# A change to a kernel

A Trainium2 kernel in raw Bass. Each change is traced through the code before it is run; then its result is given, and at the end why.

## The inputs

From the reference program:

~~~python
D_MODEL = 2048
BATCH = 1
SEQ = 256
DEPTH = 1
EPS = 1e-6
HEAD_DIM = 128
GLA_HEADS = 4
GLA_DK = 64
GLA_DV = 128
GLA_GATE_RANK = 16
GLA_TAU = 16.0
GLA_CHUNK = 64
DIL_HEADS = 12
DIL_PATTERNS = ((128, 1), (512, 4), (2048, 16))
ROPE_THETA = 500000.0
ROPE_DIM = HEAD_DIM // 4
MASK_VALUE = -1e30
PEER_HEADS = 8
PEER_NKEYS = 128
PEER_NEXPERTS = PEER_NKEYS * PEER_NKEYS
PEER_QDIM = 256
PEER_TOPK = 16
PEER_TOKEN_BLOCK = 128
GLA_QK_W = GLA_HEADS * GLA_DK
GLA_V_W = GLA_HEADS * GLA_DV
DIL_W = DIL_HEADS * HEAD_DIM
MIX_W = GLA_V_W + DIL_W
IN_SPLITS = (GLA_QK_W, GLA_QK_W, GLA_V_W, GLA_GATE_RANK, GLA_GATE_RANK, GLA_V_W, DIL_W, DIL_W, DIL_W)
IN_W = sum(IN_SPLITS)
MEM_LEN = 256
MIX_W_2 = D_MODEL
LRU_W = MIX_W_2 // 4
LRU_BLOCKS = 4
LRU_CONV = 4
LRU_C = 8.0
ML_W = 3 * MIX_W_2 // 8
ML_HEADS = 4
ML_DH = ML_W // ML_HEADS
ML_QKV_BLOCK = 4
ML_CONV = 4
ML_CHUNK = 128
MO_W = MIX_W_2 - LRU_W - ML_W
MO_HEADS = 6
MO_DH = MO_W // MO_HEADS
MOBA_BLOCK = 256
XA_DH = 128
def setup_inputs(seed=0):
    out = dict(first_inputs(seed))
    for name, value in second_inputs(seed + 1).items():
        if name != "x":
            out[name + "_2"] = value
    return out
def setup_inputs(seed=0):
    import zlib
    import numpy as np
    out = dict(_drawn_inputs(seed))
    spreads = {}
    factors = {'gla_bias_f': 2.737,
     'gla_out_g': 3.418,
     'q_norm_g': 5.546,
     'k_norm_g': 5.154,
     'mix_norm_g_2': 2.759,
     'lru_conv_b_2': 2.798,
     'lru_ba_2': 23.104,
     'lru_bx_2': 8.0,
     'ml_conv_b_2': 5.744,
     'ml_bi_2': 64.0,
     'ml_norm_g_2': 8.0,
     'xa_norm_g_2': 8.0,
     'mem_norm_g_2': 8.0,
     'final_norm_g_2': 7.48}
    for name, (base, spread) in spreads.items():
        noise = np.random.default_rng([zlib.crc32(name.encode()), seed]).standard_normal(out[name].shape)
        drawn = base * np.exp(spread * noise) if base else spread * noise
        out[name] = jnp.asarray(drawn.astype(out[name].dtype))
    for name, factor in factors.items():
        out[name] = (out[name] * factor).astype(out[name].dtype)
    return out
~~~

## The kernel

This version passes the check below. Parts that the changes do not touch are left out, as marked.

~~~python
import math
from contextlib import ExitStack
import numpy as np
import concourse.bass as bass
from concourse import mybir
F32 = mybir.dt.float32
F32R = mybir.dt.float32r
U32 = mybir.dt.uint32
I32 = mybir.dt.int32
ALU = mybir.AluOpType
ACT = mybir.ActivationFunctionType
AX = mybir.AxisListType
P = 128
D = 2048
T = 256
NT = T // P
KC = D // P
# ... lines 18 to 20 left out
GLA_H, GLA_DK, GLA_DV, GLA_RANK, GLA_CHUNK, GLA_TAU = 4, 64, 128, 16, 64, 16.0
# ... lines 22 to 25 left out
PEER_H, PEER_K, PEER_TOP = 8, 128, 16
# ... lines 27 to 64 left out
    b = np.stack([np.where(dist >= 0, -np.float32(s) * dist, NEG) for s in slopes])
    return np.ascontiguousarray(b.reshape(MO_H, NT, P, T).transpose(2, 0, 1, 3), dtype=np.float32).reshape(P, -1)
def pack(parts):
    at, n = {}, 0
    for name, a in parts.items():
        at[name] = (n, a.shape[1])
        n += a.shape[1]
    return np.ascontiguousarray(np.concatenate(list(parts.values()), axis=1)), at
def shaped(ap, *dims):
    if len(dims) == 1:
        return ap
    names = "abcd"[:len(dims)]
    return ap.rearrange(f"p ({' '.join(names)}) -> p {' '.join(names)}", **dict(zip(names, dims)))
GATE_M = 72
class Area:
    def __init__(self, *aps):
        self.aps = list(aps)
        self.used = [0] * len(aps)
    def take(self, *dims, parts=P):
        n = int(np.prod(dims))
        for i, ap in enumerate(self.aps):
            if self.used[i] + n <= ap.shape[1]:
                at = self.used[i]
                self.used[i] += n
                return shaped(ap[0:parts, at:at + n], *dims)
        raise ValueError(f"no room for {dims}")
class Chain:
    def __init__(self, eng, sem, count=0):
        self.eng, self.sem, self.count = eng, sem, count
    def __call__(self, ins):
        self.count += 1
        ins.then_inc(self.sem, 1)
        self.eng.wait_ge(self.sem, self.count)
class Program:
    def __init__(self, nc, ctx, ins, out, where):
        self.nc, self.ctx, self.ins, self.out, self.where = nc, ctx, ins, out, where
        self.chunks = self.used = self.groups = 0
        self.slot_free = [None] * SLOTS
        self.bank_free = [None] * 8
        self.out_count = {False: 0, True: 0}
        n_const = ins["consts"].shape[1]
        self.ring = self.sb("ring", NSLOT * SLOT)
        self.ring_r = self.rounded("ring_r", NSLOT * SLOT)
        self.x = self.sb("x_res", NT * D)
        self.act_t = self.sb("act_t", KC * T)
# ... lines 110 to 115 stand in the diff
        self.const = self.sb("const", n_const)
        self.sums = self.sb("sums", NT * 4 + 2)
        self.work = self.sb("work", 6144)
        self.work_r = self.rounded("work_r", 6144)
        self.banks = [ctx.enter_context(nc.psum_tensor(f"bank{i}", [P, 512], F32)) for i in range(8)]
        self.x3 = shaped(self.x[:, :], NT, D)
        self.act3 = shaped(self.act_t[:, :], KC, T)
        self.mix3 = shaped(self.mix_t[:, :], KC, T)
        self.slots = shaped(self.ring[:, :], NSLOT, SLOT)
        self.slots_r = shaped(self.ring_r[:, :], NSLOT, SLOT)
        self.pieces = shaped(self.ring[:, :], 2 * SLOTS, DEEP * 512)
        self.pieces_r = shaped(self.ring_r[:, :], 2 * SLOTS, DEEP * 512)
        self.sums3 = shaped(self.sums[:, 0:NT * 4], NT, 4)
        self.squared, self.square_count = self.lasting_sem("squared"), 0
        self.stage_sems = []
        self.loaded = [self.lasting_sem(f"slot{i}_loaded") for i in range(SLOTS)]
        self.weights_high = self.lasting_sem("weights_high")
# ... lines 133 to 138 stand in the diff
    def rounded(self, name, n):
        return self.nc.alloc_sbuf_tensor_at(name, [P, n], F32R, offset=self.nc.sbuf_base - 4 * n)
    def lasting_sem(self, name):
        return self.ctx.enter_context(self.nc.semaphore(name))
    def sem(self, name):
        self.stage_sems.append(self.nc.alloc_semaphore(name=name))
        return self.stage_sems[-1]
    def recycle(self):
        nums = sorted(s.num for s in self.stage_sems)
        starts = [n for n in nums if n - 1 not in nums]
        with self.nc.Block() as block:
            @block.gpsimd
            def _(pool):
                for a in starts:
                    b = a
                    while b in nums:
                        b += 1
                    pool.sem_clear(range(a, b))
        for s in self.stage_sems:
            self.nc.release_semaphore(s)
        self.stage_sems = []
    def load_sqrt(self, act):
        at = NT * 4
        act.activation(self.sums[:, at:at + 1], self.c("ones")[:, 0:1], ACT.Sqrt)
    def c(self, name, *dims):
        at, n = self.where[name]
        return shaped(self.const[:, at:at + n], *(dims or (n,)))
DEEP = 2
SLOTS = 16 // DEEP
PER_TICK = 4 // DEEP
AHEAD = 3
class Job:
    def __init__(self, w, kind, dest, act, m=P, keep=None, add=False, deep=None):
        self.w, self.kind, self.dest, self.act, self.m, self.add = w, kind, dest, act, m, add
        self.keep = keep or m
        self.blocks, _, _, self.cols = w.shape
        self.groups = self.cols // m if kind == "feat" else NT
# ... lines 176 to 181 stand in the diff
        return [(self, b, s) for b in range(self.blocks) for s in range(self.chunks)]
    def in_pairs(self):
        return [(self, b + e, s) for b in range(0, self.blocks, 2) for s in range(self.chunks) for e in range(2)]
class Chunk:
    def __init__(self, job, b, s):
        self.job, self.b, self.s = job, b, s
        self.opening, self.completing = s == 0, s == job.chunks - 1
        self.needs = []
class Stream:
    def __init__(self, k, order, banks=range(8), late_banks=None):
        self.k, self.chunks, self.taken, self.started = k, [], {}, 0
        open_blocks, turn = {}, 0
        for job, b, s in order:
            c = Chunk(job, b, s)
            c.n, c.slot = k.chunks, k.chunks % SLOTS
            c.load_wait = k.slot_free[c.slot]
            k.chunks += 1
            key = (id(job), b)
            if c.opening:
                pool = late_banks[key] if late_banks and key in late_banks else \
                    [banks[(turn + g) % len(banks)] for g in range(job.groups)]
                turn += job.groups
# ... lines 204 to 215 stand in the diff
                k.slot_free[c.slot] = (k.slot_used, k.used)
            self.chunks.append(c)
    def out(self, job, b):
        return self.taken[(id(job), b)]
    def at(self, job, b, s=0):
        return next(p for p, c in enumerate(self.chunks) if c.job is job and c.b == b and c.s == s)
    def load(self, sp, p):
        c = self.chunks[p]
        if c.load_wait is not None:
            sp.wait_ge(*c.load_wait)
        src = c.job.w[0] if c.job.kind == "fold" else c.job.w[c.b]
        deep = c.job.deep
        at = deep * (c.b * c.job.chunks + c.s if c.job.kind == "fold" else c.s)
        dst = shaped(self.k.pieces[:, c.slot, 0:deep * c.job.cols], deep, c.job.cols)
        sp.dma_start(dst, src[:, at:at + deep, :]).then_inc(self.k.loaded[c.slot], 16)
        self.started = p + 1
    def start(self, sp):
        for p in range(min(SLOTS, len(self.chunks))):
            self.load(sp, p)
class Beside:
    def __init__(self):
        self.load, self.scalar, self.vector, self.tensor, self.pool = [], [], [], [], []
    def runner(self, eng, programs):
        tasks = [[0, program(eng)] for program in programs]
        def at(tick):
            for task in tasks:
                while task[0] <= tick:
                    task[0] = next(task[1], math.inf)
        def rest(tick):
            while any(task[0] < math.inf for task in tasks):
                at(tick)
                tick += 1
# ... lines 248 to 253 stand in the diff
    plain = lambda ap: ap.bitcast(F32)
    def high(c):
        return k.pieces_r[:, SLOTS + c.slot, 0:c.job.deep * c.job.cols]
    def low(c):
        return k.pieces_r[:, c.slot, 0:c.job.deep * c.job.cols]
    def raw(c):
        return k.pieces[:, c.slot, 0:c.job.deep * c.job.cols]
    def parts_at(p):
        per_chunk = max(1, chunks[0].job.deep // 4)
        if chunks[0].job.deep < 4:
            return range(p // PER_TICK, p // PER_TICK + 1) if p % PER_TICK == 0 and p // PER_TICK < len(splits) else range(0)
        return range(len(splits))[p * per_chunk:(p + 1) * per_chunk]
    def split_high(act, n):
        src, hi, lo = splits[n]
        act.activation(hi, src, ACT.Copy).then_inc(act_high, 1)
    def split_low(dve, n):
        src, hi, lo = splits[n]
        dve.wait_ge(act_high, n + 1)
        dve.tensor_tensor(lo, src, plain(hi), ALU.subtract).then_inc(act_low, 1)
    def take_out(eng, c):
# ... lines 274 to 285 stand in the diff
            k.square_count += 1
            act.activation(junk[:, g, c.b, :], c.job.dest(c.b, g), ACT.Square, accum_out=k.sums3[:, g, c.b:c.b + 1]).then_inc(k.squared, 1)
    def taken_at(p):
        last = p - AHEAD * PER_TICK + PER_TICK - 1
        return [chunks[last]] if 0 <= last < len(chunks) and chunks[last].completing else []
    def at_tick(at, p):
        if p % PER_TICK == 0:
            at(p // PER_TICK)
    with nc.Block() as block:
        @block.sync
        def _(sp):
            at, rest = beside.runner(sp, beside.load)
            for p in range(len(chunks)):
                at_tick(at, p - AHEAD * PER_TICK)
                if p >= stream.started:
                    stream.load(sp, p)
            rest(len(chunks) // PER_TICK - AHEAD)
            if upcoming is not None:
                upcoming.start(sp)
        if beside.pool:
            @block.gpsimd
            def _(pool):
                at, rest = beside.runner(pool, beside.pool)
                rest(0)
        @block.scalar
        def _(act):
            at, rest = beside.runner(act, beside.scalar)
            for p in range(len(chunks) + AHEAD * PER_TICK):
                at_tick(at, p - AHEAD * PER_TICK)
                if p == len(chunks) and chunks[-1].job.add:
                    k.load_sqrt(act)
# ... lines 317 to 325 stand in the diff
                    act.wait_ge(k.loaded[c.slot], 16 * (c.n // SLOTS + 1))
                    act.activation(high(c), raw(c), ACT.Copy).then_inc(k.weights_high, 1)
                for n in parts_at(p)[1:]:
                    split_high(act, n)
            rest(len(chunks) // PER_TICK)
        @block.vector
        def _(dve):
            at, rest = beside.runner(dve, beside.vector)
            for p in range(len(chunks) + AHEAD * PER_TICK):
                at_tick(at, p - AHEAD * PER_TICK)
# ... lines 336 to 342 stand in the diff
                if p < len(chunks):
                    c = chunks[p]
                    dve.wait_ge(k.weights_high, c.n + 1)
                    dve.tensor_tensor(low(c), raw(c), plain(high(c)), ALU.subtract).then_inc(k.weights_low, 1)
                for n in parts_at(p)[1:]:
                    split_low(dve, n)
            rest(len(chunks) // PER_TICK)
        @block.tensor
        def _(pe):
            at, rest = beside.runner(pe, beside.tensor)
            for p, c in enumerate(chunks):
                at_tick(at, p)
                job = c.job
                for need in c.needs:
                    pe.wait_ge(*need)
                pe.wait_ge(k.weights_low, c.n + 1)
                a_hi, a_lo = job.act(c.s, job.deep)
                w_hi, w_lo = shaped(high(c), job.deep, job.cols), shaped(low(c), job.deep, job.cols)
                for q in range(job.deep):
                    if q % 4 == 0 and q // 4 < len(parts_at(p)):
                        pe.wait_ge(act_low, parts_at(p)[q // 4] + 1)
                    for g, i in enumerate(c.banks):
# ... lines 365 to 379 stand in the diff
                            m.then_inc(k.slot_used, 1)
            rest(len(chunks) // PER_TICK)
def normalise(k, name, src3, gain, dst3, load=None, upcoming=None, late=None, summed=False):
    nc = k.nc
    xs = shaped(k.mix_t[:, :], NT, D)
    area = Area(k.work[:, :])
    ms, sd, rstd = area.take(NT), area.take(NT), area.take(NT)
    squared, meaned, rooted = k.sem(name + "_squared"), k.sem(name + "_meaned"), k.sem(name + "_rooted")
    inverted, scaled, turned = k.sem(name + "_inverted"), k.sem(name + "_scaled"), k.sem(name + "_turned")
    own_squared, scaled_act = k.sem(name + "_own_squared"), k.sem(name + "_scaled_act")
    out_act, out_dve, arrived = k.sem(name + "_out_act"), k.sem(name + "_out_dve"), k.sem(name + "_arrived")
    half = lambda e: slice(e * D // 2, (e + 1) * D // 2)
    with nc.Block() as block:
        @block.sync
        def _(sp):
            if load is not None:
                load(sp, arrived)
            if upcoming is not None:
                upcoming.start(sp)
            if late is not None:
                late(sp)
        @block.scalar
        def _(act):
            if load is not None:
                act.wait_ge(arrived, 32)
                k.load_sqrt(act)
            if not summed:
                act.activation(xs[:, 0, :], src3[:, 0, :], ACT.Square, accum_out=ms[:, 0:1]).then_inc(squared, 1)
            act.wait_ge(meaned, 1)
            act.activation(sd[:, :], rstd[:, :], ACT.Sqrt).then_inc(rooted, 1)
            act.wait_ge(inverted, 1)
            for e in range(2):
                act.activation(xs[:, 0, half(e)], src3[:, 0, half(e)], ACT.Copy, scale=ms[:, 0:1]).then_inc(scaled_act, 1)
            for kc in range(0, KC, 2):
                act.wait_ge(turned, kc + 1)
                act.activation(dst3[:, kc, :], k.banks[kc % 8][:, 0:T], ACT.Copy, scale=gain[:, kc:kc + 1]) \
                   .then_inc(out_act, 1)
        @block.vector
        def _(dve):
            if load is not None:
# ... lines 420 to 434 left out
            for kc in range(1, KC, 2):
                dve.wait_ge(turned, kc + 1)
                dve.tensor_scalar(dst3[:, kc, :], k.banks[kc % 8][:, 0:T], gain[:, kc:kc + 1], None, ALU.mult) \
                   .then_inc(out_dve, 1)
        @block.tensor
        def _(pe):
            if load is not None:
                pe.wait_ge(arrived, 32)
            for kc in range(KC):
                if kc % (KC // 2) == 0:
                    pe.wait_ge(scaled_act, kc // (KC // 2) + 1)
                    pe.wait_ge(scaled, kc // (KC // 2) + 1)
                if kc >= 8:
                    pe.wait_ge(out_dve if kc % 2 else out_act, (kc - 8) // 2 + 1)
                for t in range(NT):
                    ins = pe.transpose(k.banks[kc % 8][:, t * P:(t + 1) * P], xs[:, t, kc * P:(kc + 1) * P],
                                       k.c("ident"))
                ins.then_inc(turned, 1)
def gla(k, name="gla", upcoming=None):
# ... lines 454 to 456 left out
    area = Area(k.act_t[:, :], k.work[:, :], k.mix_t[:, 4 * T:])
    up = area.take(512, parts=32)
# ... lines 459 to 462 left out
    keep = area.take(2, NT, GLA_H, P)
# ... lines 464 to 470 left out
    S = lambda n: k.sem(f"{name}_{n}")
# ... lines 472 to 479 left out
    B = k.banks
# ... lines 481 to 488 left out
    with nc.Block() as block:
        @block.sync
        def _(sp):
# ... lines 492 to 494 left out
            if upcoming is not None:
                upcoming.start(sp)
        @block.gpsimd
        def _(pool):
            pool.memset(keep[:, :, :, :], 0.0).then_inc(cleared, 1)
        @block.tensor
        def _(pe):
# ... lines 502 to 517 left out
            for d in range(2):
                for r in range(2):
                    for s in range(3):
                        c = s if d == 0 else 3 - s
                        for e in range(2):
                            hh = 2 * r + e
                            rows = slice(64 * (c % 2), 64 * (c % 2) + 64)
                            bank, col = inc_at(d, r, s)
                            m = pe.matmul(B[bank][64 * e:64 * e + 64, col:col + P],
# ... lines 527 to 529 left out
            for src, done, turned, out in ((q_in, q_done, q_turned, q_out), (k_in, k_done, k_turned, k_out)):
                pe.wait_ge(done, 2)
                for d in range(2):
                    if src is k_in:
                        pe.wait_ge(q_out, d + 1)
                    for r in range(2):
                        for t in range(NT):
                            m = pe.transpose(B[3 + d][:, r * T + t * P:r * T + (t + 1) * P],
                                             src[:, t, d * 256 + r * P:d * 256 + (r + 1) * P], k.c("ident"))
                    m.then_inc(turned, 1)
            pe.wait_ge(k_out, 2)
            for d in range(2):
                for e in range(2):
                    rows = slice(64 * e, 64 * e + 64)
# ... lines 544 to 551 left out
            for e in range(2):
                rows = slice(64 * e, 64 * e + 64)
                for t in range(NT):
                    for r in range(2):
                        hh = 2 * r + e
                        for d in range(2):
                            pe.matmul(o_at(t, hh), keep[:, d, e, 2 * t + r, :], h3[:, t, H_VA + hh * P:H_VA + (hh + 1) * P],
# ... lines 559 to 573 left out
        def _(act):
# ... lines 575 to 589 left out
            for d in range(2):
                act.wait_ge(q_turned, d + 1)
                act.activation(q_t[:, d, :, :].rearrange("p a b -> p (a b)"), B[3 + d][:, :], ACT.Copy).then_inc(q_out, 1)
            for d in range(2):
                act.wait_ge(k_turned, d + 1)
                act.activation(k_t[:, d, :, :].rearrange("p a b -> p (a b)"), B[3 + d][:, :], ACT.Copy).then_inc(k_out, 1)
# ... lines 596 to 604 left out
            for t in range(NT):
                act.wait_ge(y_turned, t + 1)
                act.activation(k.mix3[:, 0:4, t * P:(t + 1) * P], shaped(B[3 + t][:, :], 4, P), ACT.Copy).then_inc(y_out, 1)
        @block.vector
        def _(dve):
# ... lines 610 to 638 left out
            for s in range(3):
                for d in range(2):
                    for r in range(2):
                        bank, col = inc_at(d, r, s)
                        inc = B[bank][:, col:col + P]
# ... lines 644 to 654 left out
            for d in range(2):
                for e in range(2):
                    dve.wait_ge(scores, 2 * d + e + 1)
                    dve.copy_predicated(keep[:, d, e, :, :].rearrange("p a b -> p (a b)"),
# ... lines 659 to 673 left out
def attend(k, name, heads, q_t, k_t, v, bias, scale, out_t, area, gate=None, load=None, loads=0, upcoming=None):
    nc, B = k.nc, k.banks
# ... lines 676 to 680 left out
    S = lambda n: k.sem(f"{name}_{n}")
    scored, biased, topped, exped, divided, turned, taken, mixed, stored, arrived, inverted = (S(n) for n in (
        "scored", "biased", "topped", "exped", "divided", "turned", "taken", "mixed", "stored", "arrived", "inverted"))
    with nc.Block() as block:
        @block.sync
        def _(sp):
            if load is not None:
                load(sp, arrived)
            if upcoming is not None:
                upcoming.start(sp)
        @block.tensor
        def _(pe):
            for i in range(heads + 3):
# ... lines 694 to 699 left out
                if 2 <= i <= heads + 1:
                    h = i - 2
                    pe.wait_ge(divided, 2 * h + 2)
                    if h >= 2:
                        pe.wait_ge(taken, h - 1)
# ... lines 705 to 709 left out
                if i >= 3:
                    h = i - 3
                    pe.wait_ge(taken, h + 1)
# ... lines 713 to 718 left out
        def _(dve):
            if load is not None:
                dve.wait_ge(arrived, 16 * loads)
            for i in range(heads + 3):
                if i < heads:
# ... lines 724 to 727 left out
                    if bias is None:
# ... lines 729 to 742 left out
                if i >= 3:
                    h = i - 3
                    dve.wait_ge(mixed, h + 1)
                    if gate is None:
# ... lines 747 to 750 left out
        def _(act):
            for i in range(heads + 2):
# ... lines 753 to 759 left out
                if i >= 2:
# ... lines 761 to 764 left out
                    act.activation(pt_sb[:, h % 2, :, :].rearrange("p a b -> p (a b)"), B[2 + h % 2][:, :], ACT.Copy) \
                       .then_inc(taken, 1)
def rotate_beside(k, beside, qk_out, first, name="dil"):
# ... lines 768 to 791 left out
    def rotate(dve, half, t):
# ... lines 793 to 796 left out
        hs = slice(half * DIL_H, (half + 1) * DIL_H)
# ... lines 798 to 813 left out
    def vector(dve):
        yield first + 1
        sums(dve, 0)
        yield first + 5
        sums(dve, 1)
        yield first + 9
        rotate(dve, 0, 0)
        yield first + 13
        rotate(dve, 0, 1)
        yield first + 17
        rotate(dve, 1, 0)
        yield first + 21
        rotate(dve, 1, 1)
    def scalar(act):
        yield first + 9
# ... lines 829 to 833 left out
def dilated_turn(k, name="dil_turn", upcoming=None):
    nc, B = k.nc, k.banks
# ... lines 836 to 841 left out
    def dst(n):
        return turned_t[:, n * 2 * T:(n + 1) * 2 * T]
    with nc.Block() as block:
        @block.sync
        def _(sp):
            if upcoming is not None:
                upcoming.start(sp)
        @block.scalar
        def _(act):
            for n in range(0, NT * NH // BT, 2):
                act.wait_ge(turned, n + 1)
                act.activation(dst(n), B[n % 8][:, :], ACT.Copy).then_inc(taken_a, 1)
# ... lines 854 to 863 left out
        def _(dve):
            for n in range(1, NT * NH // BT, 2):
                dve.wait_ge(turned, n + 1)
                dve.tensor_copy(dst(n), B[n % 8][:, :]).then_inc(taken_d, 1)
SELECT_AT = (1, 2, 3, 4, 5, 6)
GATE_AT = 8
def load_query(sp, k, head, loaded):
    w = k.ins["w_query"][head] if head < PEER_H else k.ins["xa_wkv"][head - PEER_H]
    sp.dma_start(shaped(k.h[:, (head % 2) * 4096:(head % 2 + 1) * 4096], KC, 2 * PEER_K), w) \
      .then_inc(loaded[head % 2], 16)
def peer(k, query_in, keys_in, gain_in, name="peer"):
    nc, ins, B = k.nc, k.ins, k.banks
    UNITS, K, DEPTH = NT * PEER_H, PEER_TOP, 4
    wq = shaped(k.h[:, 0:8192], 2, KC, 2 * PEER_K)
# ... lines 878 to 880 left out
    xn = shaped(k.mix_t[:, :], NT, D)
# ... lines 882 to 884 left out
    TURNS = KC // 2
    slots = shaped(k.ring[:, :], DEPTH, 2, D)
    mem = shaped(k.h[:, 8192:12288], NT, D)
    act_rows = shaped(k.act_t[:, :], NT, D)
# ... lines 889 to 898 left out
    pair = area.take(2, K)
# ... lines 900 to 911 left out
    S = lambda n: k.sem(f"{name}_{n}")
# ... lines 913 to 919 left out
    with nc.Block() as block:
# ... lines 921 to 932 left out
        def _(pe):
            def query(head, p, parts, of_memory=False):
                bank = B[4 + p]
                if parts[0] == 0:
# ... lines 937 to 940 left out
                for part in parts:
                    for i in (2 * part, 2 * part + 1):
                        f, kc = divmod(i, KC)
                        if of_memory and p == 1:
                            a, w = k.act3[:, kc, f * P:(f + 1) * P], wq[:, p, kc, :]
                        else:
                            a, w = wq[:, p, kc, f * PEER_K:(f + 1) * PEER_K], k.act3[:, kc, :]
                        m = pe.matmul(bank[:, f * T:(f + 1) * T], a, w, start=kc == 0, stop=kc == KC - 1)
                if parts[-1] == KC - 1:
# ... lines 950 to 959 left out
            def first_tokens(f, t, bank):
                for kc in range(KC):
                    m = pe.matmul(bank, wq[:, 0, kc, f * PEER_K:(f + 1) * PEER_K], k.act3[:, kc, t * P:(t + 1) * P],
                                  start=kc == 0, stop=kc == KC - 1)
# ... lines 964 to 967 left out
            def add_row(n, j):
                d = n * K + j
                first, last = n % PEER_H == 0 and j == 0, n % PEER_H == PEER_H - 1 and j == K - 1
                if first and n:
                    pe.wait_ge(acc_out, 4)
                pe.wait_ge(diag_ready, d + 1)
                for c in range(4):
                    m = pe.matmul(B[c][:, :], diag[:, d % 2, :], slots[:, d % DEPTH, 1, c * 512:(c + 1) * 512], start=first, stop=last)
# ... lines 976 to 999 left out
            query(1, 1, range(KC))
            pe.wait_ge(staged_done, 1)
            score(1, 1)
            query(2, 0, range(KC))
# ... lines 1004 to 1016 left out
        def _(act):
            flat = lambda a: a.rearrange("p a b -> p (a b)")
            step = Chain(act, act_own)
            def take_query(head, p):
                act.wait_ge(query_done, head + 1)
                act.activation(flat(q_t[:, p, :, :]), B[4 + p][:, :], ACT.Copy).then_inc(query_out, 1)
            def stage(n, p):
                if n >= 2:
                    act.wait_ge(selected, n - 1)
                if n < PEER_H:
                    act.wait_ge(scored, n + 1)
                    act.activation(flat(staged[:, p, :, :]), B[6 + p][:, 0:256], ACT.Copy).then_inc(staged_done, 1)
                    act.activation(later[:, n, :], B[6 + p][:, 256:512], ACT.Copy).then_inc(stored, 1)
# ... lines 1030 to 1032 left out
                act.activation(flat(staged[:, p, :, :]), later[:, n - PEER_H, :], ACT.Copy).then_inc(staged_done, 1)
# ... lines 1034 to 1036 left out
            def weigh(n, j):
# ... lines 1038 to 1042 left out
                step(act.activation(coef[:, p, j:j + 1], gelu[:, p, j:j + 1], ACT.Copy, scale=gates[:, p, j:j + 1]))
                if d >= 2:
                    act.wait_ge(added, d - 1)
                act.activation(diag[:, d % 2, :], k.c("ident"), ACT.Copy, scale=coef[:, p, j:j + 1]).then_inc(diag_ready, 1)
            def take_memory(piece):
                head = KV0 + piece
                act.wait_ge(query_done, head + 1)
                if piece % 2 == 0:
                    dst, src = mem_k[:, piece // 2 * 512:(piece // 2 + 1) * 512], B[4][:, :]
                else:
                    dst, src = mem_v[:, :, piece // 2 * 256:(piece // 2 + 1) * 256], shaped(B[5][:, :], NT, 256)
                act.activation(dst, src, ACT.Copy).then_inc(query_out, 1)
            for f in range(2):
                act.wait_ge(first_query, f + 1)
                act.activation(q_t[:, 0, f, 0:P], B[4 + f][:, 0:P], ACT.Copy).then_inc(first_out, 1)
            for c in range(2):
                act.wait_ge(first_scored, c + 1)
                act.activation(staged[:, 0, c, :], B[6 + c][:, 0:PEER_K], ACT.Copy).then_inc(staged_done if c else first_staged, 1)
            act.wait_ge(query_done, 1)
            act.activation(q_t[:, 0, :, P:2 * P], shaped(B[0][:, 0:2 * P], 2, P), ACT.Copy).then_inc(query_out, 1)
            act.wait_ge(scored, 1)
            act.activation(later[:, 0, :], B[1][:, 0:2 * PEER_K], ACT.Copy).then_inc(stored, 1)
# ... lines 1065 to 1067 left out
            for n in range(UNITS):
# ... lines 1069 to 1071 left out
                for j in range(K):
# ... lines 1073 to 1082 left out
                    if n == PEER_H + 1 and j % 2 == 1:
                        g = j // 2
                        act.wait_ge(mem_turned, g + 1)
                        for e in range(2):
                            kc = 2 * g + e
                            m = act.activation(k.act3[:, kc, :], B[4 + g % 4][:, e * T:(e + 1) * T], ACT.Copy,
                                               scale=k.c("mem_g")[:, kc:kc + 1])
# ... lines 1090 to 1108 left out
        def _(dve):
# ... lines 1110 to 1115 left out
            def top16(src, values, index, rest_):
                dve.nop(nofuse=True)
                step(dve.max(values[:, 0:8], src))
                dve.nop(nofuse=True)
                dve.max_index(index[:, 0:8], values[:, 0:8], src)
                step(dve.match_replace(rest_, values[:, 0:8], src, -3.0e38))
                dve.nop(nofuse=True)
                step(dve.max(values[:, 8:16], rest_))
                dve.nop(nofuse=True)
                step(dve.max_index(index[:, 8:16], values[:, 8:16], rest_))
            def select(n, p):
# ... lines 1127 to 1152 left out
                step(dve.tensor_reduce(pair[:, :, :], hot[:, :, :, :], AX.X, ALU.add))
                dve.scalar_tensor_tensor(rows[:, p, :], pair[:, 0, :], float(PEER_K), pair[:, 1, :], ALU.mult, ALU.add) \
# ... lines 1155 to 1159 left out
            def take_sums(t):
                dve.wait_ge(added, (t + 1) * PEER_H * K)
                for c in range(4):
                    dst = k.x3[:, t, c * 512:(c + 1) * 512]
                    dve.tensor_tensor(dst, B[c][:, :], dst, ALU.add).then_inc(acc_out, 1)
# ... lines 1165 to 1206 left out
class SecondMemory:
    def __init__(self, k):
# ... lines 1209 to 1224 left out
        self.top4, self.diag4 = area.take(1, parts=4), area.take(4, parts=4)
        self.eights = [area.take(8) for _ in range(3)]
        self.gates_t = area.take(T, parts=8)
# ... lines 1228 to 1232 left out
        VW = ML_DH + 1
# ... lines 1234 to 1255 left out
def lru_beside(k, mem, beside, x_in, z_in, spilled, sums_out, name="lru"):
    ins, B = k.ins, k.banks[4:8]
# ... lines 1258 to 1265 left out
    S = lambda n: k.sem(f"{name}_{n}")
# ... lines 1267 to 1314 left out
    def tensor(pe):
# ... lines 1316 to 1319 left out
        for c in range(CH):
            for g, w in enumerate((wa, wx)):
# ... lines 1322 to 1356 left out
def mlstm_beside(k, mem, beside, gates_in, u_in, oz_in, lru_gates_out, a_done, name="ml"):
    ins, B = k.ins, dict(zip(range(4, 8), k.banks[4:8]))
# ... lines 1359 to 1366 left out
    VW = ML_DH + 1
    HALVES = ((0, 1, 2), (3, 4, 5))
    gates = shaped(B[7][:, 0:16], NT, 8)
    S = lambda n: k.sem(f"{name}_{n}")
# ... lines 1371 to 1375 left out
    kt_in, kt_out, scored, weighted, turned, taken, state_in, state_out, summed, num_out, n_done, ones_set = (S(n) for n in (
        "kt_in", "kt_out", "scored", "weighted", "turned", "taken", "state_in", "state_out", "summed", "num_out", "n_done",
# ... lines 1378 to 1389 left out
    def pool(gp):
# ... lines 1391 to 1395 left out
        for hh in range(ML_H):
            for i, (c, lo, hi) in enumerate(ml_pieces(hh)):
# ... lines 1398 to 1400 left out
    def vector(dve):
# ... lines 1402 to 1467 left out
        def take_k(half):
# ... lines 1469 to 1472 left out
            for e in range(2):
                rows_ = slice(64 * e, 64 * e + 64)
# ... lines 1475 to 1497 left out
        def take_state(b):
            for e in range(2):
                hh = 2 * b + e
                dve.wait_ge(state_in, hh + 1)
                for i, (c, lo, hi) in enumerate(ml_pieces(hh)):
# ... lines 1503 to 1508 left out
        for t in range(NT):
            dve.wait_ge(turned, t + 1)
            dve.tensor_copy(s_t[:, t, :, :].rearrange("p a b -> p (a b)"), B[4 + t][:, :]).then_inc(taken, 1)
        yield 32
        take_state(1)
        def take_sums(t):
            for b in range(2):
                dve.wait_ge(summed, 2 * t + b + 1)
                src = shaped(B[4 + b][:, 0:2 * VW], 2, VW)
                i = 4 * t + 2 * b
                dve.tensor_copy(num[:, i:i + 2, :], src[:, :, 0:ML_DH])
                m = dve.tensor_copy(den[:, t, 2 * b:2 * b + 2].unsqueeze(2), src[:, :, ML_DH:VW])
# ... lines 1521 to 1527 left out
        for hh in range(ML_H):
            dve.wait_ge(n_done, hh // 2 + 1)
            src = B[6 + hh // 2][:, (hh % 2) * VW:(hh % 2 + 1) * VW]
            dve.scalar_tensor_tensor(num[:, 4 + hh, :], src[:, 0:ML_DH], s_int[:, 1, hh:hh + 1], num[:, 4 + hh, :], ALU.mult, ALU.add)
            m = dve.scalar_tensor_tensor(den[:, 1, hh:hh + 1], src[:, ML_DH:VW], s_int[:, 1, hh:hh + 1], den[:, 1, hh:hh + 1],
# ... lines 1533 to 1570 left out
    def tensor(pe):
# ... lines 1572 to 1592 left out
        def values(half):
            for t in range(NT):
                for i, c in enumerate(HALVES[half]):
# ... lines 1596 to 1606 left out
        def turned_rows(half, i, bank, done):
            for b, cs in ((bank, HALVES[half][0:2]), (bank + 1, HALVES[half][2:3])):
                for e, c in enumerate(cs):
# ... lines 1610 to 1627 left out
        for b in range(2):
            for i, c in enumerate(HALVES[b]):
# ... lines 1630 to 1633 left out
        for t in range(NT):
            for hh in range(ML_H):
                for i, (c, lo, hi) in enumerate(ml_pieces(hh)):
# ... lines 1637 to 1640 left out
        def states(b):
            for e in range(2):
                hh = 2 * b + e
                at = hh * ML_DH
                for i, (c, lo, hi) in enumerate(ml_pieces(hh)):
# ... lines 1646 to 1668 left out
        pe.wait_ge(taken, 2)
# ... lines 1670 to 1673 left out
        for hh in range(ML_H):
            for i, (c, lo, hi) in enumerate(ml_pieces(hh)):
# ... lines 1676 to 1691 left out
    def scalar(act):
# ... lines 1693 to 1708 left out
        def silu(half):
            act.wait_ge(conv_done, half + 1)
            part = uc[:, 3 * half:3 * half + 3, :]
            act.activation(part, part, ACT.Silu).then_inc(silued, 1)
        def take_q(half):
            for i, (bank, cs) in enumerate(((6, HALVES[half][0:2]), (7, HALVES[half][2:3]))):
                act.wait_ge(q_in, 2 * half + i + 1)
                act.activation(q_t[:, cs[0]:cs[-1] + 1, :].rearrange("p a b -> p (a b)"), B[bank][:, 0:len(cs) * T], ACT.Copy) \
# ... lines 1717 to 1737 left out
        for b in range(3):
            act.wait_ge(y_turned, b + 1)
            act.activation(mem.rest_hi[:, 2 * b:2 * b + 2, :].rearrange("p a b -> p (a b)"), B[4 + b][:, :], ACT.Copy) \
# ... lines 1741 to 1747 left out
def lru_split_beside(k, mem, beside, lru_done, num_free, name="lru_split"):
    high, low = k.sem(f"{name}_high"), k.sem(f"{name}_low")
    def scalar(act):
# ... lines 1751 to 1753 left out
        act.activation(mem.lru_hi, mem.lru_z, ACT.Copy).then_inc(high, 1)
# ... lines 1755 to 1763 left out
def moba_beside(k, mem, beside, q_in, k_in, z_in, v_in, ml_done, ml_low, name="moba"):
    ins, B = k.ins, dict(zip(range(4, 8), k.banks[4:8]))
    q, kk, zz, v, alibi = mem.mo_q, mem.mo_k, mem.mo_z, mem.mo_v, mem.alibi
    s_sb, p_sb, pt_sb, top, den = mem.mo_s, mem.mo_p, mem.mo_pt, mem.mo_top, mem.mo_den
    S = lambda n: k.sem(f"{name}_{n}")
    arrived, scored, biased, topped, exped, inverted, divided, turned, taken, mixed, silued, stored, high, low = (S(n) for n in (
        "arrived", "scored", "biased", "topped", "exped", "inverted", "divided", "turned", "taken", "mixed", "silued",
# ... lines 1771 to 1777 left out
    def tensor_scores(pe):
        for h, tick in enumerate(MOBA_TICKS):
# ... lines 1780 to 1790 left out
    def tensor_turn(pe):
        for h, tick in enumerate(MOBA_TICKS):
            yield tick + 2
            pe.wait_ge(divided, 2 * h + 2)
            if h >= 1:
                pe.wait_ge(taken, h)
# ... lines 1797 to 1800 left out
    def tensor_mix(pe):
        for h, tick in enumerate(MOBA_TICKS):
# ... lines 1803 to 1805 left out
            pe.wait_ge(taken, h + 1)
# ... lines 1807 to 1812 left out
    def vector_score(dve):
        for h, tick in enumerate(MOBA_TICKS):
# ... lines 1815 to 1823 left out
    def vector_divide(dve):
        for h, tick in enumerate(MOBA_TICKS):
# ... lines 1826 to 1832 left out
    def vector_gate(dve):
        for h, tick in enumerate(MOBA_GATE_TICKS):
# ... lines 1835 to 1838 left out
    def vector_split(dve):
        for n, (part, tick) in enumerate(((slice(6, 8), 54), (slice(8, 12), 64))):
            yield tick
            dve.wait_ge(high, n + 1)
            dve.tensor_tensor(mem.rest_lo[:, part, :], q[:, part.start - 6:part.stop - 6, :], mem.rest_hi[:, part, :].bitcast(F32),
                              ALU.subtract).then_inc(low, 1)
    def scalar_exp(act):
        for h, tick in enumerate(MOBA_TICKS):
# ... lines 1847 to 1853 left out
    def scalar_take(act):
        for h, tick in enumerate(MOBA_TICKS):
# ... lines 1856 to 1859 left out
            act.activation(flat(pt_sb[:, h % 2, :, :]), B[6][:, :], ACT.Copy).then_inc(taken, 1)
    def scalar_silu(act):
        for n, tick in enumerate((49, 61)):
            yield tick
            act.wait_ge(*z_in[n])
            part = zz[:, 3 * n:3 * n + 3, :]
            act.activation(part, part, ACT.Silu).then_inc(silued, 1)
    def scalar_split(act):
        for n, (part, tick, heads) in enumerate(((slice(6, 8), 54, 2), (slice(8, 12), 64, 6))):
            yield tick
            act.wait_ge(stored, heads)
            act.activation(mem.rest_hi[:, part, :], q[:, part.start - 6:part.stop - 6, :], ACT.Copy).then_inc(high, 1)
# ... lines 1872 to 1876 left out
def residual_beside(k, beside, away, ml_done, back):
    def load(sp):
        for i in range(8):
            yield 50 + i
            sp.wait_ge(ml_done, NT)
            at = slice(i * 512, (i + 1) * 512)
            sp.dma_start(k.x[:, at], away[:, at]).then_inc(back, 16)
    beside.load.append(load)
def last_norm(k, arrived, name="final"):
    nc = k.nc
    gain = k.act_t[:, D:2 * D]
# ... lines 1888 to 1891 left out
    parts = [(t, slice(e * D // 2, (e + 1) * D // 2)) for t in range(NT) for e in range(2)]
    with nc.Block() as block:
        @block.sync
        def _(sp):
            for n, (t, cols) in enumerate(parts):
                sp.wait_ge(done, n + 1)
                sp.dma_start(k.out[t * P:(t + 1) * P, cols], y[:, t, cols]).then_inc(stored, 16)
            sp.wait_ge(stored, 16 * len(parts))
# ... lines 1900 to 1904 left out
        def _(dve):
# ... lines 1906 to 1913 left out
            for t, cols in parts:
                dve.scalar_tensor_tensor(y[:, t, cols], k.x3[:, t, cols], inv[:, t:t + 1], gain[:, cols], ALU.mult, ALU.mult).then_inc(done, 1)
def build(nc, ins, out, where):
    with ExitStack() as ctx:
        k = Program(nc, ctx, ins, out, where)
        h3 = shaped(k.h[:, 0:NT * H_W], NT, H_W)
        act_hi, act_lo = shaped(k.act_r[:, :], KC, T), shaped(k.act_r[:, :], KC, T)
        mix_hi, mix_lo = shaped(k.mix_r[:, :], KC, T), shaped(k.mix_r[:, :], KC, T)
# ... lines 1922 to 1927 left out
        gates_job = Job(ins["w_in_gates"], "feat", lambda b, g: gd_t, from_act, m=GATE_M, keep=32, deep=KC // 2)
# ... lines 1929 to 1943 left out
        attend(k, "dilated", DIL_H, lambda h: dil[:, h, :], lambda h: dil[:, DIL_H + h, :],
               lambda h, s: h3[:, s, H_VD + h * HD:H_VD + (h + 1) * HD], lambda h: k.c("logc", NT, T), HD ** -0.5,
               lambda h: k.mix3[:, 4 + h, :], Area(k.act_t[:, :]))
# ... lines 1947 to 1959 left out
        junk = shaped(k.work[:, 1024:5120], NT, 4, 512)
        project(k, out1, "out1", split_mix, beside=beside, junk=junk)
# ... lines 1962 to 1965 left out
        mem_q_job = Job(ins["xa_wq"], "feat", lambda b, g: k.h[:, g * T:(g + 1) * T], from_act)
# ... lines 1967 to 1975 left out
        def load_gain(sp):
            yield 1
            sp.dma_start(k.act_t[:, D:2 * D], ins["final_row"]).then_inc(gain_in, 16)
        beside = Beside()
        beside.load.append(load_gain)
        project(k, mem_out, "mem_out", split_mix[:1], beside=beside, junk=junk)
        last_norm(k, gain_in)
def second_block(k, split_act, from_act, residual):
    ins = k.ins
    mem = SecondMemory(k)
    feat = lambda at: lambda b, g: k.h[:, at(b) + g * T:at(b) + (g + 1) * T]
    gates = Job(ins["w_in_ml_gates"], "feat", lambda b, g: mem.gates_t, from_act, m=GATE_M, keep=8, deep=KC // 2)
    lru = Job(ins["w_in_lru"], "feat", feat(lambda b: (S_LRU_X, S_LRU_Z)[b]), from_act)
    ml_u = Job(ins["w_in_ml_u"], "feat", feat(lambda b: S_ML_U + b * 3 * T), from_act)
    ml_oz = Job(ins["w_in_ml_oz"], "tok", lambda b, g: mem.oz[:, g, b * 512:(b + 1) * 512], from_act)
    mo_v = Job(ins["w_in_mo_v"], "tok", lambda b, g: mem.mo_v[:, g, b * 384:(b + 1) * 384], from_act)
    mo = Job(ins["w_in_mo"], "feat", feat(lambda b: (S_MO_Q, S_MO_K, S_MO_Z)[b % 3] + b // 3 * 3 * T), from_act)
    def mixed(s, n):
        at = slice(n * s, n * s + n)
        if at.start < 4:
            return mem.lru_hi[:, at, :], mem.lru_lo[:, at, :]
        at = slice(at.start - 4, at.stop - 4)
# ... lines 1998 to 2000 left out
    stream = Stream(k, order, banks=range(4), late_banks={(id(out2), 2): (4, 5), (id(out2), 3): (6, 7)})
# ... lines 2002 to 2014 left out
    for e in range(2):
        for s, needs in enumerate(([(lru_low, 1)], [(ml_low, 2)], [(ml_low, 3), (mo_low, 1)], [(mo_low, 2)])):
# ... lines 2017 to 2022 left out
def blocks_of(w, cols):
    kk, n = w.shape
    return np.ascontiguousarray(w.reshape(kk // P, P, n // cols, cols).transpose(2, 1, 0, 3))
# ... lines 2026 to 2031 left out
def lay_out(i):
# ... lines 2033 to 2047 left out
    a["xa_wo"] = np.ascontiguousarray(i["xa_wo_2"][0].reshape(4, P, 4, 512).transpose(1, 2, 0, 3).reshape(1, P, KC, 512))
# ... lines 2049 to 2076 left out
    parts = chunk_masks()
    for n, v in (("norm1_g", "norm1_g"), ("norm2_g", "norm2_g"), ("mix_g", "mix_norm_g_2"), ("xa_g", "xa_norm_g_2"),
                 ("mem_g", "mem_norm_g_2")):
        parts[n] = columns(i[v])
    a["consts"], where = pack(parts)
    return a, where
def kernel(**inputs):
# ... lines 2084 to 2087 left out
    ins = {name: nc.dram_tensor(f"in_{name}_dram", a.shape, mybir.dt.from_np(a.dtype), kind="ExternalInput").ap()
           for name, a in arrays.items()}
    out = nc.dram_tensor("out_0_dram", [T, D], F32, kind="ExternalOutput").ap()
# ... lines 2091 to 2093 left out
~~~

## The check

Each version is built for the chip and then run in the instruction-level simulator with its race detector on. The run must end, and the outputs must be finite and agree with the reference within bounds. A version can fail by a data race, a semaphore race, a deadlock, NaN or inf, wrong values, a read of memory that it has not written, or a refusal by the build. The simulator fills memory that was never written with NaN and refuses most reads of bytes that still belong to an earlier tile.

## Change 1, to the kernel above

~~~diff
--- before.py
+++ after.py
@@ -110,6 +110,7 @@
         self.act_r = self.rounded("act_r", KC * T)
         self.mix_t = self.sb("mix_t", KC * T)
         self.mix_r = self.rounded("mix_r", KC * T)
+        self.act_mix_r = self.rounded("act_mix_r", 2 * KC * T)
         self.mem_kv = self.sb("mem_kv", 2 * XA_H * T)
         self.h = self.sb("h", 13312)
         self.h_r = self.rounded("h_r", 13312)
@@ -133,6 +134,7 @@
         self.weights_low = self.lasting_sem("weights_low")
         self.slot_used = self.lasting_sem("slot_used")
         self.group_done = self.lasting_sem("group_done")
+        self.group_part, self.parts = self.lasting_sem("group_part"), 0
         self.group_out = {False: self.lasting_sem("group_out"), True: self.lasting_sem("group_added")}
     def sb(self, name, n):
         return self.ctx.enter_context(self.nc.sbuf_tensor(name, [P, n], F32))
@@ -176,6 +178,7 @@
         self.deep = deep or DEEP
         self.chunks = KC // self.deep
         self.add_waits = ()
+        self.by_vector = add or kind == "feat"
         if kind == "fold":
             self.blocks, self.chunks = 4, 4 // self.deep
     def in_order(self):
@@ -204,12 +207,14 @@
                 open_blocks[key] = pool, [k.bank_free[i] for i in pool]
             c.banks, c.bank_waits = open_blocks[key]
             if c.completing:
-                c.before, c.added_before = k.groups, k.out_count[job.add]
+                c.parts_before = k.parts
+                k.parts += job.groups if job.kind == "feat" else 0
+                c.before, c.added_before = k.groups, k.out_count[job.by_vector]
                 for i in c.banks:
                     k.groups += 1
-                    k.out_count[job.add] += 1
-                    k.bank_free[i] = (k.group_out[job.add], k.out_count[job.add])
-                self.taken[key] = (k.group_out[job.add], k.out_count[job.add])
+                    k.out_count[job.by_vector] += 1
+                    k.bank_free[i] = (k.group_out[job.by_vector], k.out_count[job.by_vector])
+                self.taken[key] = (k.group_out[job.by_vector], k.out_count[job.by_vector])
                 k.slot_free[c.slot] = (k.group_done, k.groups)
             else:
                 k.used += 1
@@ -248,6 +253,7 @@
         return at, rest
 def project(k, stream, name, splits=(), upcoming=None, beside=None, junk=None):
     nc = k.nc
+    pair = shaped(k.act_mix_r[:, :], 2, KC, T)
     beside = beside or Beside()
     chunks = stream.chunks
     act_high, act_low = k.sem(name + "_act_high"), k.sem(name + "_act_low")
@@ -274,12 +280,19 @@
         job = c.job
         for g, i in enumerate(c.banks):
             eng.wait_ge(k.group_done, c.before + g + 1)
-            if job.add:
+            if job.kind == "feat":
+                eng.wait_ge(k.group_part, c.parts_before + g + 1)
+                dst = job.dest(c.b, g)
+                eng.tensor_tensor(dst, k.banks[i][0:job.keep, T:2 * T], dst, ALU.add).then_inc(k.group_out[True], 1)
+            elif job.add:
                 dst = job.dest(c.b, g)
                 eng.tensor_tensor(dst, k.banks[i][:, 0:job.cols], dst, ALU.add).then_inc(k.group_out[True], 1)
             else:
-                src = k.banks[i][0:job.keep, 0:T] if job.kind == "feat" else k.banks[i][:, 0:job.cols]
-                eng.activation(job.dest(c.b, g), src, ACT.Copy).then_inc(k.group_out[False], 1)
+                eng.activation(job.dest(c.b, g), k.banks[i][:, 0:job.cols], ACT.Copy).then_inc(k.group_out[False], 1)
+    def take_part(act, c):
+        for g, i in enumerate(c.banks):
+            act.wait_ge(k.group_done, c.before + g + 1)
+            act.activation(c.job.dest(c.b, g), k.banks[i][0:c.job.keep, 0:T], ACT.Copy).then_inc(k.group_part, 1)
     def squares(act, c):
         for g in range(NT):
             act.wait_ge(k.group_out[True], c.added_before + g + 1)
@@ -317,9 +330,11 @@
                 for n in parts_at(p)[:1]:
                     split_high(act, n)
                 for c in taken_at(p):
-                    if not c.job.add:
+                    if c.job.kind == "feat":
+                        take_part(act, c)
+                    elif not c.job.by_vector:
                         take_out(act, c)
-                    elif junk is not None:
+                    elif c.job.add and junk is not None:
                         squares(act, c)
                 if p < len(chunks):
                     c = chunks[p]
@@ -336,7 +351,7 @@
                 for n in parts_at(p)[:1]:
                     split_low(dve, n)
                 for c in taken_at(p):
-                    if c.job.add:
+                    if c.job.by_vector:
                         for need in c.job.add_waits:
                             dve.wait_ge(*need)
                         take_out(dve, c)
@@ -365,15 +380,17 @@
                         if c.opening and q == 0 and c.bank_waits[g] is not None:
                             pe.wait_ge(*c.bank_waits[g])
                         bank = k.banks[i]
-                        for part, (a, w) in enumerate(((a_hi, w_hi), (a_hi, w_lo), (a_lo, w_hi))):
-                            start = c.opening and q == 0 and part == 0
-                            stop = c.completing and q == job.deep - 1 and part == 2
-                            if job.kind == "feat":
-                                m = pe.matmul(bank[0:job.m, 0:T], w[:, q, g * job.m:(g + 1) * job.m], a[:, q, :],
-                                              start=start, stop=stop)
-                            else:
+                        first, last = c.opening and q == 0, c.completing and q == job.deep - 1
+                        if job.kind == "feat":
+                            kc, mine = c.s * job.deep + q, slice(g * job.m, (g + 1) * job.m)
+                            both = lambda: pe.matmul(bank[0:job.m, :], w_hi[:, q, mine], pair[:, :, kc, :], start=first, stop=last)
+                            rest_ = lambda: pe.matmul(bank[0:job.m, T:2 * T], w_lo[:, q, mine], a_hi[:, q, :], start=False, stop=False)
+                            for do in (both, rest_) if first else (rest_, both):
+                                m = do()
+                        else:
+                            for part, (a, w) in enumerate(((a_hi, w_hi), (a_hi, w_lo), (a_lo, w_hi))):
                                 m = pe.matmul(bank[:, 0:job.cols], a[:, q, g * P:(g + 1) * P], w[:, q, :],
-                                              start=start, stop=stop)
+                                              start=first and part == 0, stop=last and part == 2)
                         if q == job.deep - 1 and c.completing:
                             m.then_inc(k.group_done, 1)
                         elif q == job.deep - 1 and g == job.groups - 1:
~~~

### Trace

1. The diff, hunk by hunk.
- `Program`: adds `act_mix_r`, an F32R view of 8192 elements, declared just after `mix_r`.
- Adds the lasting semaphore `group_part` and the counter `k.parts`.
- `Job`: adds `by_vector = add or kind == "feat"`.
- `Stream`: adds `parts_before`. `out_count`, `bank_free` and `taken` are keyed by `by_vector`, so feat outputs move from `group_out[False]` to `group_out[True]`.
- `project`: adds `pair`, which is `[P, 2, KC, T]` over `act_mix_r`.
- `take_out`/`take_part`: for feat, ScalarE copies bank columns 0:T to the destination, then VectorE adds columns T:2T.
- Scalar and vector loops: new dispatch on kind and `by_vector`.
- Tensor loop: for feat, two matmuls per k-tile (512 wide and 256 wide) replace three 256-wide ones. Token jobs keep three.

2. What does `act_mix_r` cover? `rounded` places a view at `sbuf_base - 4 * n`. Here n = 8192, so 32768 bytes ending at the base. `act_t` is 4096 floats (16384 bytes) and so is `mix_t`. Between them stands only `act_r`, another view, and `mix_r` also relies on the base being the end of `mix_t`. So `pair[:, 0]` is `act_t` and `pair[:, 1]` is `mix_t`. No SBUF is added.

3. Who writes these bytes before the first read? The tuples of `split_act` are left out. `split_low` computes `src - plain(hi)`, so hi cannot lie over src. With `act3` as source, the printed views fit hi in `mix_hi` and lo in `act_lo`, both F32R. The product sums w_hi times both halves, so it does not matter which half holds hi. The writes use the names `act_r` and `mix_r` and the read uses `act_mix_r`; the bytes and the dtype agree. Ordering is by `pe.wait_ge(act_low, parts_at(p)[q // 4] + 1)`, and each `act_low` follows its own `act_high` wait, so both halves of a part are written. Every feat job printed takes `from_act`, so the hard-wired `pair` matches.

4. Is the k-tile right? `kc = c.s * job.deep + q`. For gates, deep 8: s=0 gives 0 to 7 and s=1 gives 8 to 15. For deep 2: s=3 gives 6, 7 and s=7 gives 14, 15. Those are the tiles the weight load takes through `at = deep * c.s`. The indices agree.

5. Accumulation. Opening, q=0: `both` has start=True over 512 fp32 columns, exactly one 2 KiB bank. The Trainium skill's PSUM page says such a start clears the bits over the bank and quadrants written and overwrites. Then `rest_` adds w_lo·a_hi into T:2T with start=False, on set bits. Middle tile: `rest_`, then `both`, all adding. Last tile: `rest_`, then `both` with stop=True. The final `m` is `both`, so `group_done` follows the last write, and MATMULs complete in program order. Columns 0:T hold one of w_hi·lo and w_hi·hi, and T:2T holds the other plus w_lo·hi. Their sum is the old three-term result.

6. Operand legality. The moving operand is 2×256 = 512 elements from partition 0, the maximum of 512. The stationary slice is 128 or 72 columns. The output `bank[0:job.m, :]` starts at partition 0. The moving AP has three dimensions and the output two, with equal counts; the Trainium skill does not say that their ranks must match. VectorE's add has one PSUM input and one SBUF input, both on `0:keep`. It therefore does not meet the limit of one PSUM tensor input. Gates keep 32 or 8 rows, matching their destinations.

7. Can ScalarE and VectorE meet in one bank? `take_part` waits `group_done` at before+g+1 and increments `group_part` on the copy. VectorE waits `group_part` at `parts_before+g+1` before it touches that bank or destination. While VectorE reads group 0's bank, ScalarE may be in group 1's: a different bank. PE reopens a bank after `group_out[True]`, which follows the VectorE add and therefore the ScalarE copy. No collision remains, and the read-after-write on `dst` is covered by the same semaphore.

8. Counts. For a first feat job with four groups, `parts_before` is 0, the copies raise `group_part` to 4, and the adds wait 1 to 4. A following token job leaves `k.parts` alone. Each semaphore has one incrementing engine: `group_part` ScalarE, `group_out[True]` VectorE, `group_out[False]` ScalarE. VectorE takes feat and add chunks in stream order, so the shared count is in construction order. `squares` uses `added_before` from the same key, and its branch requires `c.job.add`. No ambiguous wait appears.

9. Does moving completion to VectorE create a queue cycle? With PER_TICK 2 and AHEAD 3, chunk n is taken at p = n+5. Beside tick t runs at p = 2t+6, ahead of that trip's take. Chunk 7 is taken at p=12; tick 3 runs earlier in p=12, tick 4 at p=14. So a VectorE beside program at tick 3 that waits for chunk 7 would now block its own producer, where formerly ScalarE would have supplied it. Tick 4 is safe.

10. Follow that hazard in printed consumers. `scalar_silu` waits on feat `z_in` at ticks 49 and 61, but on ScalarE, which formerly produced the output at the same position in its own queue and so already kept this distance. VectorE now takes at the equal position. The VectorE ticks of `lru_beside` and most of those of `mlstm_beside` and `moba_beside` are left out, so an early VectorE wait is neither shown nor excluded.

11. A second form of cycle: PE opening chunk 8 may wait for chunk 7's bank, released at VectorE's p=12. PE has by then run beside ticks up to 4. VectorE ahead of the take has run ticks up to 3, and has issued `weights_low` through chunk 11, so PE's weight wait is met. A VectorE task at tick 3 or earlier waiting on PE's tick 5 or later would close a cycle; no printed pair shows that. ScalarE at p=12 needs weights only through chunk 11, whose slot was released by chunk 3. The direct chain closes.

12. Remaining places. `add_waits` is empty for feat by default. The WAR on a feat destination is no earlier than before, since ScalarE's copy stands in the old take position; VectorE's write comes later and `taken` now publishes that later count. The end of each block covers later stages.

13. Forecast: the change should pass. The riskiest new access is VectorE's in-place add on a bank and destination just handled by ScalarE; `eng.wait_ge(k.group_part, c.parts_before + g + 1)` closes it. The residual risk is first a deadlock through an unseen VectorE beside tick, then a builder objection to the three-dimensional moving operand. Neither follows from the printed lines.

Verdict before the run: it passes the check (chance of passing: 75 in 100).

### Result

The version read memory that it had not written, or went out of bounds.

~~~text
RuntimeError: Attempt to read data for sbuf tensor act_mix_r_52 (id: 13) accessed memory that's potentially conflicting with
  - act_r_50 (line 142, 
~~~

## Trying a fix

The message says that a read through `act_mix_r_52` met bytes that `act_r_50` holds. Line 142 is the `alloc_sbuf_tensor_at` in `rounded`; the rest is cut. `build` forms `act_lo` from `k.act_r` and `mix_hi` from `k.mix_r`, and the split likely writes its halves through these. The added `pair` then lets `both` read the same addresses through a third tensor, which nothing has written. Step 3 called this sound because bytes and dtype agree, but the check also distinguishes the tensor. Waiting on `act_low` does not help. A repair must make writer and reader use one tensor. Making `act_r` and `mix_r` slices of `act_mix_r` does so for every user, including the other half of `pair`, which would meet the same refusal; changing `build` alone could leave mixed names.

~~~diff
--- before.py
+++ after.py
@@ -108,8 +108,8 @@
         self.x = self.sb("x_res", NT * D)
         self.act_t = self.sb("act_t", KC * T)
-        self.act_r = self.rounded("act_r", KC * T)
         self.mix_t = self.sb("mix_t", KC * T)
-        self.mix_r = self.rounded("mix_r", KC * T)
         self.act_mix_r = self.rounded("act_mix_r", 2 * KC * T)
+        self.act_r = self.act_mix_r[:, 0:KC * T]
+        self.mix_r = self.act_mix_r[:, KC * T:2 * KC * T]
         self.mem_kv = self.sb("mem_kv", 2 * XA_H * T)
         self.h = self.sb("h", 13312)
~~~

Both halves are now written and read through `act_mix_r`, so the 512-column read finds its own tensor's bytes; addresses, waits and the SBUF total stay as they were. The slices still accept indexing, `shaped` and `bitcast`, as printed users need; a left-out use that requires a tensor handle would fail the build. The larger risk is a fault that the early stop hid: a VectorE beside task waiting ahead of its own feat take, or the rank mismatch in `both`. Chance of passing: 77 in 100.

The patched version passed the check.

The run confirms that reader and writer need one tensor, and the patch only quiets the check: the program issues the same instructions on the same bytes under the same waits. It was not run on a chip. It adds no wait and gives up no part of the change: `both` still reads 512 columns. "which nothing has written" holds of the printed lines; the split tuples are left out, so the names written there, and mixed names after changing `build` alone, were guesses. That the other half of `pair` would meet the same refusal was inferred too, since the message is cut.

## Why change 1 failed

The rule is ownership by tensor: for this check, most reads, that of `both` among them, must go through the tensor through which their bytes were last written, or a slice of it; in the patched version that is `act_mix_r`. It comes from the check's text, "still belong to an earlier tile", and from the message. The kernel before the change aliases these bytes too, but its matmuls read `a_hi` and `a_lo`, likely the same views that were written (`from_act` is left out).

On a chip. Only the checker objects to this; by the code and the pages no harm to the result on a chip follows (not run).

The trace in hindsight. Step 3 went wrong: it wrote "the bytes and the dtype agree" and closed on the address, as if a tensor were known by its bytes alone. `rounded` returns a new named tensor each time. That, with the check's text on bytes that still belong to an earlier tile, made the mismatch of names the finding. Step 2 found the overlap correctly (4 × 8192 = 32768 bytes) but treated it only as a question of space and position.

Step 13 therefore forecast a pass, which was false, and ranked the wrong residual risks: a deadlock and a builder objection to the moving operand. Neither appeared, and the patched version passes with the VectorE take-out and the moving operand of `both` unchanged. Step 6 also words one point wrongly: "It therefore does not meet the limit of one PSUM tensor input" should say that the add, with exactly one PSUM input, is at the limit and within it. The counts in steps 4, 8, 9 and 11 hold on recount.

To carry over. When a change adds a further `alloc_sbuf_tensor_at` view over bytes written through other views, check that each read goes through the tensor through which its bytes were last written, or a slice of it, besides checking address and dtype.
